# A change to a kernel

A Trainium2 kernel in raw Bass. Each change is traced through the code before it is run; then its result is given, and at the end why.

## The inputs

From the reference program:

~~~python
D_MODEL = 1024
BATCH = 1
SEQ = 512
DEPTH = 1
N_MEM = 256
D_MIX = D_MODEL
D_HYENA = D_MIX // 2
HYENA_GROUPS = 8
HYENA_ORDER = 2
D_MLSTM = D_MIX - D_HYENA
MLSTM_HEADS = 4
MLSTM_HEAD_DIM = D_MLSTM // MLSTM_HEADS
MLSTM_CHUNK = 64
FILTER_BANDS = 16
FILTER_EMB = 1 + 2 * FILTER_BANDS
FILTER_HIDDEN = 64
FILTER_DIRS = 2
FILTER_CH = HYENA_ORDER * FILTER_DIRS * D_HYENA
FILTER_OUT_SCALE = 0.05
DECAY_TARGET = 1e-2
SHORT_DECAY_PCT = 0.3
LONG_DECAY_PCT = 1.5
XATTN_HEADS = 4
XATTN_HEAD_DIM = D_MODEL // XATTN_HEADS
D_FF = 4 * D_MODEL
EPS = 1e-6
HY_COLS = (HYENA_ORDER + 1) * D_HYENA
ML_QK_COLS = 2 * D_MLSTM
ML_GATE_COLS = 4 * MLSTM_HEADS
D_IN_PROJ = HY_COLS + ML_QK_COLS + 2 * D_MLSTM + ML_GATE_COLS
DEPTH_2 = 2
CONV_WIDTH = 512
CONV_K = 3
SWA_HEADS = 8
SWA_KV_HEADS = 2
SWA_HEAD_DIM = 64
WINDOW = 128
SWA_BLOCK = 128
GLA_HEADS = 4
GLA_DK = 64
GLA_DV = 128
GLA_GATE_RANK = 16
GLA_GATE_TAU = 16.0
GLA_CHUNK = 64
MLA_HEADS = 4
MLA_Q_RANK = 256
MLA_NOPE = 64
def setup_inputs(seed=0):
    out = dict(first_inputs(seed))
    for name, value in second_inputs(seed + 1).items():
        if name != "x":
            out[name + "_2"] = value
    return out
def setup_inputs(seed=0):
    import zlib
    import numpy as np
    out = dict(_drawn_inputs(seed))
    spreads = {}
    factors = {'hy_filt_freq1': 8.0,
     'hy_filt_freq2': 8.0,
     'hy_norm_g': 4.785,
     'ml_conv_b': 5.215,
     'ml_norm_g': 4.918,
     'norm_x_g': 8.0,
     'norm_mem_g': 8.0,
     'norm_ff_g': 3.277,
     'ev_sinks_2': 8.0,
     'od_gla_b_gate_2': 7.186,
     'od_gla_norm_g_2': 8.0,
     'od_mla_q_norm_g_2': 8.0,
     'od_mla_kv_norm_g_2': 8.0}
    for name, (base, spread) in spreads.items():
        noise = np.random.default_rng([zlib.crc32(name.encode()), seed]).standard_normal(out[name].shape)
        drawn = base * np.exp(spread * noise) if base else spread * noise
        out[name] = jnp.asarray(drawn.astype(out[name].dtype))
    for name, factor in factors.items():
        out[name] = (out[name] * factor).astype(out[name].dtype)
    return out
~~~

## The kernel

This version passes the check below. Parts that the changes do not touch are left out, as marked.

~~~python
import math
from contextlib import ExitStack
import numpy as _np
import concourse.bass as bass
from concourse import mybir
P = 128
T = 512
D = 1024
KT = D // P
HALF = T // 2
HALVES = slice(0, HALF), slice(HALF, T)
N_MEM = 256
D_ML = 512
# ... lines 14 to 16 left out
PANEL = KT * PANEL_COLS
# ... lines 18 to 20 left out
W_SCALE = 1024.0
DESCALE = 1.0 / W_SCALE
# ... lines 23 to 48 left out
class Ring:
    def __init__(self, banks, done, free):
        self.banks, self.done, self.free, self.n, self.at = banks, done, free, 0, {}
    def take(self, key):
        assert key not in self.at, key
        self.at[key] = self.n
        self.n += 1
        return self.banks[self.at[key] % len(self.banks)]
    def bank(self, key):
        return self.banks[self.at[key] % len(self.banks)]
    def freed_sem(self, key):
        return self.free[self.at[key] % len(self.free)]
# ... lines 61 to 64 left out
    def freed_at(self, key):
        return self.at[key] // len(self.banks) + 1
# ... lines 67 to 69 left out
def build(nc, x_in, mem_in, weights, params, small_w, const, dft, y_out):
    with ExitStack() as ctx:
        def sb(name, *shape):
            return ctx.enter_context(nc.sbuf_tensor(name, [P, *shape], F32))
        sems = {}
        def sem(name):
            if name not in sems:
                sems[name] = ctx.enter_context(nc.semaphore(name))
            return sems[name]
        psum_a = [ctx.enter_context(nc.psum_tensor(f"psum_a{i}", [P, 512], F32)) for i in range(4)]
        psum_b = [ctx.enter_context(nc.psum_tensor(f"psum_b{i}", [P, 512], F32)) for i in range(3)]
        psum_den = ctx.enter_context(nc.psum_tensor("psum_den", [P, 512], F32))
        A = Ring(psum_a, sem("a_done"), [sem(f"a_free{i}") for i in range(4)])
        B = Ring(psum_b, sem("b_done"), [sem(f"b_free{i}") for i in range(3)])
        G = Ring(psum_b + [psum_den], sem("g_done"), [sem(f"g_free{i}") for i in range(4)])
        X = sb("X", KT, T)
        U = sb("U", KT, T)
        MIX = sb("MIX", KT, T)
        def parts(region, tiles, width):
            return region.bitcast(F16).rearrange("p (l k t) -> p l k t", l=2, k=tiles)
        U16 = parts(U[:, :, :].rearrange("p a b -> p (a b)"), KT, T)
        MIX16 = parts(MIX[:, :, :].rearrange("p a b -> p (a b)"), KT, T)
# ... lines 92 to 101 left out
        EPS = sb("EPS", 2)
        TABLE = sb("TABLE", 1)
        ARENA_N = 20800
        ARENA = sb("ARENA", ARENA_N)
        def par(name, j=0, p=P):
            return PAR[0:p, PARAM[name][0] + j:PARAM[name][0] + j + 1]
# ... lines 108 to 110 left out
        ident, ones, ones_wide = con("ident"), con("ones")[:, 0:P], con("ones")
# ... lines 112 to 114 left out
            def take(self, *shape):
                n = int(_np.prod(shape))
                v = ARENA[:, self.at:self.at + n]
                self.at += n
                assert self.at <= ARENA_N, self.at
                if len(shape) == 2:
                    v = v.rearrange("p (a b) -> p a b", a=shape[0])
                if len(shape) == 3:
                    v = v.rearrange("p (a b c) -> p a b c", a=shape[0], b=shape[1])
                return v
        m = Arena()
# ... lines 126 to 138 stand in the diff
        HD = m.take(4, T)
        ZSP = m.take(4, T)
# ... lines 141 to 150 left out
        EVEN = U[:, 4:8, :]
        token_tile = lambda tt: slice(HALF * (tt % 2) + tt // 2, HALF * (tt % 2 + 1), 2)
# ... lines 153 to 188 left out
        BC = m.take(2, T)
# ... lines 190 to 199 left out
        CQ, CKV, KR = VML[:, 0:2, :], VML[:, 2:3, :], VML[:, 3:4, :]
# ... lines 201 to 204 left out
        LG = m.take(2, T)
# ... lines 206 to 250 left out
                self.low_steps = [(("low", c), tiles) for c, tiles in chunks] + both
                self.high_steps = both + [(("high", c), tiles) for c, tiles in chunks]
# ... lines 253 to 275 left out
        def _(pe):
            def reuse(R, key):
                bank = R.take(key)
                if R.uses_before(key):
                    pe.wait_ge(R.freed_sem(key), R.uses_before(key))
                return bank
# ... lines 282 to 297 left out
            def project_panel(name, q, rhs, width=T, first_wait=None, inside=None, after=None, home=None):
                w, g = panel(home)
                panel_of[name, q] = g
                w = w.rearrange("p l (k c) -> p l k c", k=KT)
                for pair in (((0, 1),) if first_wait else ((0,), (1,))):
                    banks = {m: reuse(A, (name, 2 * q + m)) for m in pair}
                    for kt in range(KT):
                        if first_wait:
                            first_wait(kt)
                        for m in pair:
                            last = product(banks[m][:, 0:width], lambda l: w[:, l, kt, m * P:(m + 1) * P],
                                           lambda l: rhs[:, l, kt, 0:width], kt == 0, kt == KT - 1)
                            if kt == KT - 1:
                                last.then_inc(A.done, 1)
                        if inside and kt == KT // 2 - 1:
                            inside(pair[0])
                    if after:
                        after(pair[0])
                released[g] = A.done, A.n
            def rows_panel(name, q, src, row_tiles, after=None):
                w, g = panel()
                panel_of[name, q] = g
                w = w.rearrange("p l (k c) -> p l k c", k=KT)
                for tt in range(row_tiles):
                    bank = reuse(A, (name, q, tt))
                    for kt in range(KT):
                        last = product(bank[:, 0:PANEL_COLS], lambda l: src[:, l, kt, tt * P:(tt + 1) * P],
                                       lambda l: w[:, l, kt, :], kt == 0, kt == KT - 1)
                    last.then_inc(A.done, 1)
                    if after:
                        after(tt)
                released[g] = A.done, A.n
# ... lines 330 to 409 left out
            def mean_sum(name, half):
# ... lines 411 to 413 left out
                for kt in (KT - 2, KT - 1):
                    key = x_tile(name, kt, half)
                    pe.wait_ge(A.freed_sem(key), A.freed_at(key))
# ... lines 417 to 475 left out
            rows_panel("v1", 0, U16, 4)
# ... lines 477 to 482 left out
            for j in range(4):
# ... lines 484 to 494 stand in the diff
            for h in range(4):
                for d in range(2):
                    bank = reuse(A, ("m_bcast", h, d))
                    nc.tensor.matmul(bank[:, :], ident[0:64, row_of(d, h):row_of(d, h) + 1].to_broadcast([64, P]),
                                     ROWS[0:64, 5, :], start=True, stop=True).then_inc(A.done, 1)
# ... lines 500 to 503 left out
                in_tile(3 * h + 1)
# ... lines 505 to 528 stand in the diff
                    pe.wait_ge(sem(f"{name}_squared"), h + 1)
                    last = nc.tensor.matmul(bank[0:64, :], sel(h), sq(h), start=h == 0, stop=h == heads - 1)
                last.then_inc(R.done, 1)
            def head_roots(name, heads, rows, back, R=A):
                pe.wait_ge(sem(f"{name}_inverse"), 1)
                for h in range(heads):
                    bank = reuse(R, ("rn", name, h))
                    nc.tensor.matmul(bank[:, :], back(h), rows, start=True, stop=True).then_inc(R.done, 1)
            one_row = lambda h: selcol[:, 63 - h:127 - h]
            row_back = lambda h: ident[0:64, h:h + 1].to_broadcast([64, P])
# ... lines 539 to 548 left out
            def turn_z(o):
                for tt in range(4):
                    bank = reuse(B, ("zt", o, tt))
                    for ct in range(4):
                        if tt == 0 and o == 1:
                            pe.wait_ge(sem("z_gated"), ct + 1)
                        if tt == 0 and o == 0:
                            pe.wait_ge(A.freed_sem(("in", ct)), A.freed_at(("in", ct)))
                        last = nc.tensor.transpose(bank[:, ct * P:(ct + 1) * P], HY[:, ct, token_tile(tt)], ident)
# ... lines 558 to 574 left out
                    if kt:
                        last.then_inc(A.done, 1)
# ... lines 577 to 589 stand in the diff
                transform("spec", o, 1, (HS, HD))
                if o == 0:
# ... lines 592 to 600 left out
            def out_tile(j, tiles):
                if len(out_panels) <= j // 2:
                    w, g = panel()
                    panel_of.setdefault("out", g)
                    out_panels.append((w.rearrange("p l (k c) -> p l k c", k=KT), g))
# ... lines 606 to 612 stand in the diff
                        last.then_inc(A.done, 1)
                        released[g] = A.done, A.at["out", j] + 1
            out_tile(0, range(4, 8))
            head_sums("hy", 4, lambda h: PR[h], lambda ct: half[:, 62 - 2 * ct:126 - 2 * ct])
            out_tile(1, range(4, 8))
            out_tile(2, range(4, 8))
            head_roots("hy", 4, ZT[0:64, 0, :], lambda ct: gback[:, ct, :], B)
# ... lines 620 to 622 left out
            tile_list["out"] = [(("out", j), j, slice(0, T), j // 2 if j % 2 else None) for j in range(4)]
            project("out", 8, MIX16, tail="x", middle=lambda: norm_sum("mem", 0), first=2)
# ... lines 625 to 630 left out
            def row_turns(R, b):
                pe.wait_ge(sem(f"{R.name}_prob"), b + 1)
                for n, grp in enumerate(R.trans(b)):
# ... lines 634 to 637 left out
            def row_program(R, score, meanwhile=None):
# ... lines 639 to 647 left out
                pe.wait_ge(B.freed_sem(key), B.freed_at(key))
            project_panel("km", 0, MEM16, N_MEM, first_wait=low_whole("mem"), home=IN_ARENA[0])
# ... lines 650 to 658 left out
            def xa_scores(h):
                for key in [("km", 2 * h + n) for n in range(2)] + [("qx", 2 * h + n) for n in range(2)]:
                    pe.wait_ge(A.freed_sem(key), A.freed_at(key))
                row_scores(XA, h, score_xa)
            def xa_outputs(h):
                for mt in range(2):
                    pe.wait_ge(A.freed_sem(("vm", h, mt)), A.freed_at(("vm", h, mt)))
                key = ("xa", "t", h, 1)
                pe.wait_ge(B.freed_sem(key), B.freed_at(key))
# ... lines 668 to 673 left out
            project_panel("qx", 0, U16, first_wait=low_whole("x"))
# ... lines 675 to 693 left out
            def copied(name):
                return lambda kt: pe.wait_ge(A.freed_sem((name, kt)), A.freed_at((name, kt)))
            project("xo", 8, MIX16, first_wait=copied("ox"), tail="ff")
            def mlp(M):
# ... lines 698 to 753 left out
                end = len(M.high_steps) - 2
# ... lines 755 to 967 left out
        def when_free(eng, R, key):
            eng.wait_ge(R.freed_sem(key), R.freed_at(key))
        def when_done(eng, R, key):
            eng.wait_ge(R.done, R.done_at(key))
        BIAS = {"ln_mix0": "mix_b0", "ln_ffn0": "ffn_b0", "ln_mix1": "mix_b1", "ln_ffn1": "ffn_b1"}
# ... lines 973 to 979 left out
        def _(act):
            steps = [0]
            def link(ins):
                steps[0] += 1
                ins.then_inc(sem("act_step"), 1)
                act.wait_ge(sem("act_step"), steps[0])
# ... lines 986 to 1007 left out
            def high(ready, n, out, src, signal, bias=None):
                act.wait_ge(ready, n)
                if bias is None:
                    nc.scalar.activation(out, src, ACT.Copy).then_inc(sem(signal), 1)
                else:
                    nc.scalar.activation(out, src, ACT.Identity, bias=bias).then_inc(sem(signal), 1)
# ... lines 1014 to 1026 left out
            def copy_out(R, key, out, src, func=ACT.Copy, scale=1.0):
                when_done(act, R, key)
                nc.scalar.activation(out, src, func, scale=scale).then_inc(R.freed_sem(key), 1)
            def root_rows(name, out, n, R=B):
                key = ("ss", name)
                when_done(act, R, key)
                nc.scalar.activation(out, R.bank(key)[0:64, :], ACT.Sqrt, bias=EPS[0:64, 0:1], scale=1.0 / n).then_inc(R.freed_sem(key), 1)
# ... lines 1034 to 1070 left out
            def first_tiles(M, j, half=None):
                cols, ext = (slice(0, T), ()) if half is None else (HALVES[half], (half,))
                for m in range(2):
                    key = (M.name, M.ups[0], j, m) + ext
                    when_done(act, A, key)
                    nc.scalar.activation(TS[:, 2 * (j % 2) + m, cols], A.bank(key)[:, 0:cols.stop - cols.start],
                                         ACT.Silu if M.gated else ACT.Relu, scale=DESCALE).then_inc(A.freed_sem(key), 1)
            def hidden_high(M, j):
                for m in range(2):
# ... lines 1080 to 1083 left out
                    nc.scalar.activation(G16[:, 0, 2 * j + m, :], GF[:, 2 * (j % 2) + m, :], ACT.Copy).then_inc(sem(f"hidden_high_{M.name}"), 1)
# ... lines 1085 to 1102 left out
            def layer_norm(name, meanwhile=None):
                n = NORMS_LN.index(name)
                root_table()
                for half in range(2):
# ... lines 1107 to 1112 left out
                    for kt in range(KT):
                        x, bias = in_x(kt, half), par(BIAS[name], kt)
                        if name == "ln_ffn1":
                            high(sem(f"gained_{name}"), 8 * half + kt + 1, U[:, kt, HALVES[half]], x, "y_ready", bias)
                        elif kt % 2:
                            high(sem(f"biased_{name}"), 4 * half + kt // 2 + 1, U16[:, 0, kt, HALVES[half]], x, f"high_{name}")
                        else:
                            act.wait_ge(sem(f"gained_{name}"), 8 * half + kt + 1)
                            nc.scalar.activation(U16[:, 0, kt, HALVES[half]], x, ACT.Identity, bias=bias)
                            nc.scalar.activation(x, x, ACT.Identity, bias=bias).then_inc(sem(f"high_{name}"), 1)
# ... lines 1123 to 1140 left out
            def conv_tile(j):
                return HY[:, j, :] if j < 12 else QK[:, j - 12, :]
# ... lines 1143 to 1145 left out
            def centre_tap(j):
                when_done(act, A, ("in", j))
                nc.scalar.activation(conv_tile(j), A.bank(("in", j))[:, :], ACT.Identity, bias=par("conv_b", j),
                                     scale=par("conv_w1", j)).then_inc(sem("centre_tap"), 1)
            def sine(n):
                act.wait_ge(sem("sine_arg"), n + 1)
                nc.scalar.activation((SINE[0:64, 2, :], HID[0:64, :])[n], SINE[0:64, 0, :], ACT.Sin).then_inc(sem("sine"), 1)
# ... lines 1153 to 1159 stand in the diff
            centre_tap(13)
            when_free(act, A, ("gate", 1))
            link(nc.scalar.activation(ROWS[0:64, 2, :], ROWS[0:64, 1, :], ACT.Abs))
            link(nc.scalar.activation(ROWS[0:64, 2, :], ROWS[0:64, 2, :], ACT.Exp, scale=-1.0))
            nc.scalar.activation(ROWS[0:64, 2, :], ROWS[0:64, 2, :], ACT.Ln, bias=1.0).then_inc(sem("softplus"), 1)
# ... lines 1165 to 1173 left out
            sine(0)
            v1_copy(0)
# ... lines 1176 to 1184 stand in the diff
                    act.wait_ge(sem("decay_arg"), 6 * h + n + 1)
                else:
                    when_free(act, A, ("m_bcast", h, d))
                span = slice(j * P, T) if d == 0 else slice(0, (j + 1) * P)
                nc.scalar.activation(EXPW[:, d, span], EXPW[:, d, span], ACT.Exp, scale=-1.0).then_inc(sem("decay"), 1)
# ... lines 1190 to 1192 left out
            for h in range(4):
# ... lines 1194 to 1199 left out
                for n in range(4, 8):
                    decay_exp(h, n)
# ... lines 1202 to 1212 stand in the diff
                    copy_out(B, ("zt", o, tt), ZT[:, tt, :], B.bank(("zt", o, tt))[:, :])
            def even_copies(what, o, kt):
                for part in range(2):
# ... lines 1216 to 1218 left out
                        when_free(act, A, ("spec", 0, kt, part, 1))
                    key = (what, o, kt, part, 0)
# ... lines 1221 to 1236 stand in the diff
                if o == 0:
                    used(("og", 1))
                    turned(1)
            for ct in range(4):
                act.wait_ge(sem("z_gated"), 5 + ct)
                nc.scalar.activation(PR[ct], HY[:, ct, :], ACT.Square).then_inc(sem("hy_squared"), 1)
            root_rows("hy", ZT[0:64, 1, :], 64)
            for ct in range(4):
                key = ("rn", "hy", ct)
                high(B.freed_sem(key), B.freed_at(key), MIX16[:, 0, ct, :], HY[:, ct, :], "hy_high")
            act.wait_ge(sem("hy_low"), 4)
# ... lines 1248 to 1284 left out
            def ox_high(h):
                for j in (2 * h, 2 * h + 1):
                    when_done(act, A, ("ox", j))
                    nc.scalar.activation(MIX16[:, 0, j, :], A.bank(("ox", j))[:, :], ACT.Copy).then_inc(sem("high_ox"), 1)
# ... lines 1289 to 1320 left out
            def output_high(name, tiles, first):
                for j in range(tiles):
                    when_done(act, A, (name, j))
                    nc.scalar.activation(MIX16[:, 0, first + j, :], A.bank((name, j))[:, :], ACT.Copy).then_inc(sem(f"high_{name}"), 1)
# ... lines 1325 to 1382 left out
            for t in range(2):
                ready = nc.scalar.activation(BC[:, t, :], LG[:, t, :], ACT.Abs)
            link(ready)
            for t in range(2):
                ready = nc.scalar.activation(BC[:, t, :], BC[:, t, :], ACT.Exp, scale=-1.0)
# ... lines 1388 to 1412 left out
            for n in range(3):
                src, scale = (CQ[:, n, :], 1 / 16) if n < 2 else (CKV[:, 0, :], 128 ** -0.5)
# ... lines 1415 to 1481 left out
        def _(dve):
            steps = [0]
            def link(ins):
                steps[0] += 1
                ins.then_inc(sem("dve_step"), 1)
                dve.wait_ge(sem("dve_step"), steps[0])
# ... lines 1488 to 1500 left out
            def low(ready, n, out, src, high_part, signal):
                dve.wait_ge(sem(ready), n)
                nc.vector.tensor_tensor(out, src, high_part, ALU.subtract).then_inc(sem(signal), 1)
# ... lines 1504 to 1515 left out
            def norm(name, src, out, gain):
                first, second = arrivals(name)
# ... lines 1518 to 1535 left out
            def arrivals(name):
# ... lines 1537 to 1542 left out
                else:
                    for key, kt, cols, q in tile_list[source]:
                        def add(key=key, kt=kt, cols=cols, q=q):
# ... lines 1546 to 1566 left out
            def inverse_rows(name, out, src, R=B):
                when_free(dve, R, ("ss", name))
                nc.vector.reciprocal(out, src).then_inc(sem(f"{name}_inverse"), 1)
# ... lines 1570 to 1585 left out
            def row_max(R, b):
# ... lines 1587 to 1590 left out
                for s in range(R.banks):
# ... lines 1592 to 1597 left out
                    else:
# ... lines 1599 to 1604 left out
                        ins = nc.vector.scalar_tensor_tensor(out=out, in0=src, scalar=R.scale, in1=mask, op0=ALU.mult, op1=ALU.add)
# ... lines 1606 to 1633 left out
            def mlp(M, scaled=None):
                def hidden(j, half=None):
                    cols, ext = (slice(0, T), ()) if half is None else (HALVES[half], (half,))
                    n = cols.stop - cols.start
                    for m in range(2):
# ... lines 1639 to 1651 left out
                        else:
                            ins = nc.vector.tensor_tensor(g, ts, ts, ALU.mult)
# ... lines 1654 to 1686 left out
            nc.vector.tensor_scalar(taps, taps, DESCALE, None, ALU.mult).then_inc(sem("taps_scaled"), 1)
# ... lines 1688 to 1698 left out
            def conv(j):
# ... lines 1700 to 1704 left out
                nc.vector.scalar_tensor_tensor(out=y[:, 0:T - 1], in0=bank[:, 1:T], scalar=par("conv_w2", j), in1=y[:, 0:T - 1],
                                               op0=ALU.mult, op1=ALU.add).then_inc(A.freed_sem(("in", j)), 1)
# ... lines 1707 to 1731 left out
            nc.vector.tensor_tensor_scan(ROWS[0:32, 5, :], ROWS[0:32, 0, :], ROWS[0:32, 0, :], 0.0, ALU.max, ALU.max).then_inc(sem("max_rows"), 1)
# ... lines 1733 to 1738 left out
            nc.vector.tensor_tensor(ROWS[0:64, 2, :], ROWS[0:64, 4, :], ROWS[0:64, 5, :], ALU.add).then_inc(sem("m_rows"), 1)
# ... lines 1740 to 1744 left out
            def sine_arg(n):
# ... lines 1746 to 1752 left out
                link(nc.vector.tensor_scalar(k, k, magic, None, ALU.subtract))
                for c in (c1, c2, c3):
                    link(nc.vector.scalar_tensor_tensor(out=arg, in0=k, scalar=-c, in1=arg, op0=ALU.mult, op1=ALU.add))
# ... lines 1756 to 1759 left out
            when_done(dve, B, "a_cols")
            nc.vector.tensor_copy(AS[:, :, :], B.bank("a_cols")[:, 0:256].rearrange("p (a b) -> p a b", a=4)).then_inc(B.freed_sem("a_cols"), 1)
            when_free(dve, B, "a_cols")
            spans = (lambda j: slice(j * P, T), lambda j: slice(0, (j + 1) * P))
            def decay_arg(h, n):
                j, d = n // 2, n % 2
                key = ("m_bcast", h, d)
                if j == 0:
                    when_done(dve, A, key)
                nc.vector.tensor_scalar(EXPW[:, d, spans[d](j)], A.bank(key)[:, spans[d](j)], AS[:, j, 32 * d + h:32 * d + h + 1], 0.0,
                                        ALU.subtract, ALU.max).then_inc(sem("decay_arg") if j < 3 else A.freed_sem(key), 1)
            for h in range(4):
                decay_arg(h, 0)
                decay_arg(h, 1)
# ... lines 1774 to 1780 stand in the diff
                    nc.vector.scalar_tensor_tensor(out=PROB[:, 4 * d + j, spans[d](j)], in0=B.bank(("ml_s", h, j))[:, spans[d](j)],
                                                   scalar=P ** -0.5, in1=EXPW[:, d, spans[d](j)], op0=ALU.mult, op1=ALU.mult)\
# ... lines 1783 to 1798 left out
            def taps(o, tt):
# ... lines 1800 to 1802 left out
                nc.vector.tensor_tensor(HS[:, tt, :], f, b, ALU.add).then_inc(sem("taps"), 1)
                nc.vector.tensor_tensor(HD[:, tt, :], f, b, ALU.subtract).then_inc(sem("taps"), 1)
            def filter_windows(o, numbers):
                for n in numbers:
                    tt, d = divmod(n, 2)
                    key, R = ("filt", o, tt, d), filter_ring(o, tt, d)
                    when_done(dve, R, key)
# ... lines 1810 to 1812 left out
                    nc.vector.tensor_tensor(PR[2 * (tt % 2) + d], R.bank(key)[:, :], window, ALU.mult).then_inc(R.freed_sem(key), 1)
                    if d and tt:
# ... lines 1815 to 1843 stand in the diff
                        h = (HC, HSN)[part]
# ... lines 1845 to 1849 left out
                    when_done(dve, A, odd)
                    e = EVEN[:, 2 * kt + part, :]
                    nc.vector.tensor_tensor(minus, e, A.bank(odd)[:, :], ALU.subtract)
                    nc.vector.tensor_tensor(plus, e, A.bank(odd)[:, :], ALU.add).then_inc(A.freed_sem(odd), 1)
            def multiply(o, kt):
                when_free(dve, A, ("spec", o, kt, 1, 1))
                for sign in range(2):
# ... lines 1857 to 1868 left out
                    nc.vector.tensor_tensor(YC[tile], PR[0], PR[1], ALU.subtract).then_inc(sem("product"), 1)
                    dve.wait_ge(sem("sine_parts"), 4 * o + n + 1)
                    nc.vector.tensor_tensor(YS[tile], PR[2], PR[3], ALU.add).then_inc(sem("product"), 1)
            def mirror(o, kt):
                dve.wait_ge(sem("product"), 8 * o + 4 * kt + 4)
                for y, h in ((YC, HC), (YS, HSN)):
# ... lines 1875 to 1887 stand in the diff
                dve.wait_ge(sem("sine_parts"), 4 * o + 2)
# ... lines 1889 to 1895 left out
                for ct in range(4):
                    key = ("y", o, ct)
                    when_done(dve, A, key)
# ... lines 1899 to 1901 left out
                    nc.vector.scalar_tensor_tensor(out=z, in0=z, scalar=par(f"skip{o}", ct),
                                                   in1=A.bank(key)[:, :].rearrange("p (a t) -> p a t", a=2),
                                                   op0=ALU.mult, op1=ALU.add).then_inc(A.freed_sem(key), 1)
                if o == 0:
                    dve.wait_ge(sem("mirrored"), 2)
                    filter_windows(1, range(3, 8))
                    used(("og", 1))
# ... lines 1909 to 1913 left out
            first, second = arrivals("x")
# ... lines 1915 to 1927 left out
            def km_low(q):
                for j in (2 * q, 2 * q + 1):
                    dve.wait_ge(sem("high_km"), j + 1)
                    nc.vector.scalar_tensor_tensor(out=KM16[:, 1, j, :], in0=A.bank(("km", j))[:, 0:N_MEM], scalar=DESCALE,
                                                   in1=KM16[:, 0, j, :], op0=ALU.mult, op1=ALU.subtract).then_inc(A.freed_sem(("km", j)), 1)
            def qx_low(q):
                for j in (2 * q, 2 * q + 1):
                    dve.wait_ge(sem("high_qx"), j + 1)
                    nc.vector.scalar_tensor_tensor(out=QX16[:, 1, j, :], in0=A.bank(("qx", j))[:, :], scalar=DESCALE,
                                                   in1=QX16[:, 0, j, :], op0=ALU.mult, op1=ALU.subtract).then_inc(A.freed_sem(("qx", j)), 1)
# ... lines 1938 to 2080 left out
            def mla_query(h):
                key = ("mq", h)
                when_done(dve, A, key)
                turned(QM[0:96, h, :], A.bank(key), cos, slice(0, 96)).then_inc(sem("mla_q_parts"), 1)
# ... lines 2085 to 2089 left out
                nc.vector.tensor_tensor(QM[rows, h, :], QM[rows, h, :], MU[rows, :], ALU.add).then_inc(sem("mla_q_ready"), 1)
# ... lines 2091 to 2102 left out
            nc.vector.reciprocal(RINV[0:64, :], ROOT[0:64, :]).then_inc(sem("lat_inverse"), 1)
# ... lines 2104 to 2138 left out
            when_done(dve, A, ("go", 3))
            row_max(MLA, 2)
            row_norm(MLA, 1)
            inverse_rows("gla", RINV[0:64, :], ROOT[0:64, :], G)
# ... lines 2143 to 2145 left out
            for h in range(4):
                scale_rows(("rn", "gla", h), OGL[:, h, :], OGL[:, h, :], par("gla_norm"))
            row_norm(MLA, 3)
            for h in range(4):
                low("gla_high", h + 1, MIX16[:, 1, h, :], OGL[:, h, :], MIX16[:, 0, h, :], "gla_low")
# ... lines 2151 to 2155 left out
        @block.gpsimd
        def _(pool):
# ... lines 2158 to 2163 stand in the diff
                ins.then_inc(sem("pool_step"), 1)
                pool.wait_ge(sem("pool_step"), steps[0])
            def norm_low(name, src, parts16, halves=None):
                for half in (range(n_pieces(name)) if halves is None else halves):
                    for kt in range(KT):
                        pool.wait_ge(sem(f"high_{name}"), 8 * half + kt + 1)
                        out, high_part = parts16[:, 1, kt, HALVES[half]], parts16[:, 0, kt, HALVES[half]]
                        nc.gpsimd.tensor_tensor(out, src(kt, half), high_part, ALU.subtract).then_inc(sem(f"low_{name}"), 1)
            for kt in range(KT):
                pool.wait_ge(sem("high_mix"), kt + 1)
                nc.gpsimd.tensor_tensor(U16[:, 1, kt, HALVES[0]], in_qk(kt, 0), U16[:, 0, kt, HALVES[0]], ALU.subtract).then_inc(sem("low_mix0"), 1)
            pool.wait_ge(sem("tables_landed"), 16)
            for h in range(4):
                for n in range(8):
                    j, d = n // 2, n % 2
                    if d == 0:
                        pool.wait_ge(sem("prob_raw"), 4 * h + j + 1)
                    else:
# ... lines 2182 to 2197 stand in the diff
                    nc.gpsimd.tensor_tensor(HY[:, ct, :], HY[:, ct, :], HY[:, 4 + 4 * o + ct, :], ALU.mult).then_inc(sem("z_gated"), 1)
            def mlp(M):
                for n in range(2 * M.groups):
                    pool.wait_ge(sem(f"hidden_high_{M.name}"), n + 1)
                    nc.gpsimd.tensor_tensor(G16[:, 1, n, :], GF[:, n % 4, :], G16[:, 0, n, :], ALU.subtract)\
# ... lines 2203 to 2211 left out
            def sum_x(name, half):
                out = ROOT[:, HALVES[half]]
                for kt in range(KT - 2):
                    when_free(pool, A, x_tile(name, kt, half))
                    if kt:
                        ins = nc.gpsimd.tensor_tensor(out, in_x(0, half) if kt == 1 else out, in_x(kt, half), ALU.add)
# ... lines 2218 to 2286 left out
def _down_panels(w):
    n = w.shape[0] // 512
    low, high = [[w[512 * c:512 * c + 512, h:h + 512].reshape(4, P, 512).transpose(1, 0, 2).reshape(P, PANEL) for c in range(n)] for h in (0, 512)]
# ... lines 2290 to 2338 left out
    for name, key, layer in (("norm_mix", "norm_mix_g", 0), ("norm_x", "norm_x_g", 0), ("norm_mem", "norm_mem_g", 0),
                             ("norm_ff", "norm_ff_g", 0), ("hy_norm", "hy_norm_g", 0), ("ml_norm", "ml_norm_g", 0),
                             ("mix_g0", "ln_mix_g_2", 0), ("mix_g1", "ln_mix_g_2", 1), ("mix_b0", "ln_mix_b_2", 0),
                             ("mix_b1", "ln_mix_b_2", 1), ("ffn_g0", "ln_ffn_g_2", 0), ("ffn_g1", "ln_ffn_g_2", 1),
                             ("ffn_b0", "ln_ffn_b_2", 0), ("ffn_b1", "ln_ffn_b_2", 1), ("gla_b", "od_gla_b_gate_2", 0),
                             ("gla_norm", "od_gla_norm_g_2", 0), ("q_norm", "od_mla_q_norm_g_2", 0),
# ... lines 2345 to 2359 left out
    for name, key in (("filt_b1", "hy_filt_b1"), ("filt_f1", "hy_filt_freq1"),
                      ("filt_b2", "hy_filt_b2"), ("filt_f2", "hy_filt_freq2")):
# ... lines 2362 to 2435 left out
~~~

## The check

Each version is built for the chip and then run in the instruction-level simulator with its race detector on. The run must end, and the outputs must be finite and agree with the reference within bounds. A version can fail by a data race, a semaphore race, a deadlock, NaN or inf, wrong values, a read of memory that it has not written, or a refusal by the build. The simulator fills memory that was never written with NaN and refuses most reads of bytes that still belong to an earlier tile. The race detector takes semaphore waits and drains, with what follows from them, as order. Queue order serves between TensorE's matmuls and transposes, except in the row-tile case below; on another engine it does not order a compute instruction's write after an earlier compute instruction's read, whatever the distance. It also counts as data races, when nothing orders them, two engines on one PSUM bank and 32-partition quadrant, reads included; two matmuls from different row tiles of one tiling mode into one bank and quadrant; and two Pool instructions in which different Q7 cores both read or both write the same 16 partitions, the cores being counted from each operand's start partition. A wait on an engine's compute instruction covers its earlier compute instructions. Most reads of SBUF or PSUM bytes last written under another tensor's name are refused, padding included.

## Change 1, to the kernel above

~~~diff
--- before.py
+++ after.py
@@ -126,13 +126,18 @@
         HY = m.take(12, T)
         after_hy = m.at
         QK = m.take(8, T)
-        V1 = m.take(4, D_ML)
+        V1 = m.take(4, 4 * (P + 1)).rearrange("p t (h c) -> p t h c", h=4)
         OG = m.take(4, T)
-        ROWS = m.take(7, T)
+        GUARD = m.take(4, 64)
+        DEN = m.take(4, 8)
+        SUMS = m.take(2, 16)
+        ROWS = m.take(6, T)
         AS = m.take(4, 64)
         EXPW = m.take(2, T)
         SINE = m.take(3, T)
         PROB = MIX
+        slot_of = lambda n: (0, n) if n < 4 else (1, 7 - n)
+        HT = lambda tt: QK[:, 4:8, (3 - tt) * P:(4 - tt) * P]
         m = Arena(after_hy)
         HC = m.take(4, T)
         HSN = m.take(4, T)
@@ -484,11 +489,15 @@
                 last = nc.tensor.transpose(bank[:, j * 64:(j + 1) * 64], ROWS[0:64, 0, j * P:(j + 1) * P], ident[0:64, 0:64])
             last.then_inc(B.done, 1)
             rows_panel("v1", 1, U16, 4)
+            pe.wait_ge(sem("m_rows"), 1)
+            bank = reuse(B, "m_cols")
+            for j in range(4):
+                last = nc.tensor.transpose(bank[:, j * 64:(j + 1) * 64], ROWS[0:64, 2, j * P:(j + 1) * P], ident[0:64, 0:64])
+            last.then_inc(B.done, 1)
             pe.wait_ge(sem("qk_ready"), 8)
+            pe.wait_ge(sem("ones_column"), 1)
             selcol = con("selcol")
             row_of = lambda d, h: 32 * d + h
-            key_order = ((0, 1, 2, 3), (3, 2, 1, 0))
-            spans = (lambda j: slice(j * P, T), lambda j: slice(0, (j + 1) * P))
             def ml_score(h, j):
                 bank = reuse(B, ("ml_s", h, j))
                 nc.tensor.matmul(bank[:, :], QK[:, 4 + h, j * P:(j + 1) * P], QK[:, h, :], start=True, stop=True).then_inc(B.done, 1)
@@ -505,24 +514,27 @@
                 in_tile(3 * h + 2)
                 if h == 0:
                     pe.wait_ge(A.freed_sem(("v1", 1, 3)), A.freed_at(("v1", 1, 3)))
-                for d in range(2):
-                    bank = reuse(A, ("ml_num", h, d))
-                    for n, j in enumerate(key_order[d]):
+                for n in range(8):
+                    d, t = slot_of(n)
+                    if n % 3 == 0:
+                        bank = reuse(A, ("ml_num", h, n // 3))
+                    c = (P + 1) * (n % 3)
+                    keys = range(t + 1) if d == 0 else range(3, t - 1, -1)
+                    for j in keys:
                         pe.wait_ge(sem("prob_ready"), 8 * h + (2 * j + 1 if d == 0 else 8))
-                        r = row_of(d, h)
-                        nc.tensor.matmul(psum_den[0:64, spans[d](j)], selcol[:, 63 - r:127 - r], PROB[:, 4 * d + j, spans[d](j)],
-                                         start=h + d + n == 0, stop=h == 3 and d == 1 and n == 3, skip_group_check=True)
-                        last = nc.tensor.matmul(bank[:, spans[d](j)], V1[:, j, h * P:(h + 1) * P], PROB[:, 4 * d + j, spans[d](j)],
-                                                start=n == 0, stop=n == 3)
-                    last.then_inc(A.done, 1)
-            project_panel("og", 0, U16)
-            pe.wait_ge(sem("den_inverse"), 1)
-            for h in range(4):
-                for d in range(2):
-                    bank = reuse(A, ("rd", h, d))
-                    nc.tensor.matmul(bank[:, :], ident[0:64, row_of(d, h):row_of(d, h) + 1].to_broadcast([64, P]),
-                                     ROWS[0:64, 1, :], start=True, stop=True).then_inc(A.done, 1)
-            project_panel("og", 1, U16)
+                        last = nc.tensor.matmul(bank[:, c:c + P + 1], PROB[:, 4 * d + j, t * P:(t + 1) * P], V1[:, j, h, :],
+                                                start=j == keys[0], stop=j == keys[-1])
+                    if n % 3 == 2 or n == 7:
+                        last.then_inc(A.done, 1)
+            rows_panel("og", 0, U16, 4)
+            rows_panel("og", 1, U16, 4)
+            def ml_turns():
+                for h in range(4):
+                    pe.wait_ge(sem("ml_scaled"), h + 1)
+                    bank = reuse(B, ("rn", "ml", h))
+                    for tt in range(4):
+                        last = nc.tensor.transpose(bank[:, tt * P:(tt + 1) * P], HT(tt)[:, h, :], ident)
+                    last.then_inc(B.done, 1)
             def head_sums(name, heads, sq, sel, R=B):
                 bank = reuse(R, ("ss", name))
                 for h in range(heads):
@@ -577,13 +589,12 @@
             turn_z(0)
             pe.wait_ge(sem("sine"), 2)
             filters(0, range(8))
-            head_sums("ml", 4, lambda h: EVEN[:, h, :], one_row)
             pe.wait_ge(sem("fdft_landed"), 16)
             for o in range(2):
                 pe.wait_ge(B.freed_sem(("zt", o, 3)), B.freed_at(("zt", o, 3)))
                 transform("zspec", o, 0, (ZT, ZT))
                 if o == 0:
-                    head_roots("ml", 4, ROWS[0:64, 3, :], row_back)
+                    ml_turns()
                 pe.wait_ge(sem("taps"), 8 * (o + 1))
                 transform("spec", o, 0, (HS, HD))
                 transform("zspec", o, 1, (ZT, ZT))
@@ -606,7 +617,10 @@
                 w, g = out_panels[j // 2]
                 bank = A.bank(("out", j)) if ("out", j) in A.at else reuse(A, ("out", j))
                 for kt in tiles:
-                    pe.wait_ge(sem("hy_low" if kt < 4 else "ml_low"), kt % 4 + 1)
+                    if kt < 4:
+                        pe.wait_ge(sem("hy_low"), kt + 1)
+                    else:
+                        pe.wait_ge(B.freed_sem(("rn", "ml", kt - 4)), B.freed_at(("rn", "ml", kt - 4)))
                     last = product(bank[:, :], lambda l: w[:, l, kt, (j % 2) * P:(j % 2 + 1) * P], lambda l: MIX16[:, l, kt, :],
                                    kt == 4, kt == 3)
                     if kt == 3:
@@ -1153,7 +1167,7 @@
             def v1_copy(q):
                 for tt in range(4):
                     key = ("v1", q, tt)
-                    copy_out(A, key, V1[:, tt, q * 256:(q + 1) * 256], A.bank(key)[:, 0:256], scale=DESCALE)
+                    copy_out(A, key, V1[:, tt, 2 * q:2 * q + 2, 0:P], A.bank(key)[:, 0:256].rearrange("p (a b) -> p a b", a=2), scale=DESCALE)
                 used(("v1", q))
             split(3)
             centre_tap(12)
@@ -1176,9 +1190,8 @@
             sine(1)
             for tt in range(4):
                 key = ("v1", 1, tt)
-                copy_out(A, key, V1[:, tt, 256:512], A.bank(key)[:, 0:256], scale=DESCALE)
-            act.wait_ge(sem("m_rows"), 1)
-            nc.scalar.activation(ROWS[0:64, 6, :], ROWS[0:64, 2, :], ACT.Exp, scale=-1.0).then_inc(sem("guard"), 1)
+                copy_out(A, key, V1[:, tt, 2:4, 0:P], A.bank(key)[:, 0:256].rearrange("p (a b) -> p a b", a=2), scale=DESCALE)
+            copy_out(B, "m_cols", GUARD[:, :, :], B.bank("m_cols")[:, 0:256].rearrange("p (a b) -> p a b", a=4), ACT.Exp, -1.0)
             def decay_exp(h, n):
                 j, d = n // 2, n % 2
                 if j < 3:
@@ -1202,11 +1215,21 @@
                 for j in (3 * h + 1, 3 * h + 2):
                     centre_tap(j)
                     in_used(j)
-                for d in range(2):
-                    copy_out(A, ("ml_num", h, d), QK[:, 4 * d + h, :], A.bank(("ml_num", h, d))[:, :])
-            for j in range(4):
-                copy_out(A, ("og", j), OG[:, j, :], A.bank(("og", j))[:, :], ACT.Sigmoid, DESCALE)
-                if j == 1:
+                for k, n in enumerate((3, 3, 2)):
+                    key = ("ml_num", h, k)
+                    when_done(act, A, key)
+                    slots = A.bank(key)[:, 0:n * (P + 1)].rearrange("p (s c) -> p s c", s=n)
+                    for d in range(2):
+                        first, end = max(3 * k, 4 * d), min(3 * k + n, 4 * d + 4)
+                        if first < end:
+                            out = QK[:, 4 * d + h, (first - 4 * d) * P:(end - 4 * d) * P].rearrange("p (s c) -> p s c", c=P)
+                            nc.scalar.activation(out, slots[:, first - 3 * k:end - 3 * k, 0:P], ACT.Copy)
+                    nc.scalar.activation(DEN[:, h, 3 * k:3 * k + n], slots[:, :, P], ACT.Copy).then_inc(A.freed_sem(key), 1)
+            for q in range(2):
+                for tt in range(4):
+                    key = ("og", q, tt)
+                    copy_out(A, key, OG[:, tt, q * 256:(q + 1) * 256], A.bank(key)[:, 0:256], ACT.Sigmoid, DESCALE)
+                if q == 0:
                     used(("og", 0))
             def turned(o):
                 for tt in range(4):
@@ -1221,16 +1244,21 @@
                     copy_out(A, key, EVEN[:, 2 * kt + part, :], A.bank(key)[:, :])
             turned(0)
             root_table()
-            for h in range(4):
-                act.wait_ge(sem("ml_gated"), h + 1)
-                nc.scalar.activation(EVEN[:, h, :], QK[:, h, :], ACT.Square).then_inc(sem("ml_squared"), 1)
-            root_rows("ml", ROWS[0:64, 2, :], P)
+            for tt in range(4):
+                act.wait_ge(sem("ml_gated"), tt + 1)
+                for h in range(4):
+                    ready = nc.scalar.activation(EVEN[:, tt, h * P:(h + 1) * P], HT(tt)[:, h, :], ACT.Square,
+                                                 accum_out=SUMS[:, 0, 4 * h + tt:4 * h + tt + 1])
+            link(ready)
+            nc.scalar.activation(SUMS[:, 1, :], SUMS[:, 0, :], ACT.Sqrt, bias=EPS[:, 0:1], scale=1.0 / P).then_inc(sem("ml_root"), 1)
             for o in range(2):
                 even_copies("zspec", o, 0)
                 if o == 0:
                     for h in range(4):
                         key = ("rn", "ml", h)
-                        high(A.freed_sem(key), A.freed_at(key), MIX16[:, 0, 4 + h, :], QK[:, h, :], "ml_high")
+                        when_done(act, B, key)
+                        nc.scalar.activation(MIX16[:, 0, 4 + h, :], B.bank(key)[:, :], ACT.Identity, scale=par("ml_norm", h))\
+                            .then_inc(sem("ml_high"), 1)
                 even_copies("spec", o, 0)
                 even_copies("zspec", o, 1)
                 even_copies("spec", o, 1)
@@ -1774,7 +1802,7 @@
                 for n in range(8):
                     j, d = n // 2, n % 2
                     if h and n == 0:
-                        when_done(dve, A, ("ml_num", h - 1, 1))
+                        when_done(dve, A, ("ml_num", h - 1, 2))
                     if d == 0:
                         when_done(dve, B, ("ml_s", h, j))
                     dve.wait_ge(sem("decay"), 8 * h + n + 1)
@@ -1815,29 +1843,45 @@
                         taps(o, tt - 1)
                     if n == 7:
                         taps(o, 3)
-            when_done(dve, A, ("ml_num", 3, 1))
-            dve.wait_ge(sem("guard"), 1)
-            link(nc.vector.tensor_scalar(ROWS[0:64, 1, :], psum_den[0:64, :], -1.0, None, ALU.mult))
-            link(nc.vector.tensor_tensor(ROWS[0:64, 1, :], psum_den[0:64, :], ROWS[0:64, 1, :], ALU.max))
-            link(nc.vector.tensor_tensor(ROWS[0:64, 1, :], ROWS[0:64, 1, :], ROWS[0:64, 6, :], ALU.max))
-            nc.vector.reciprocal(ROWS[0:64, 1, :], ROWS[0:64, 1, :]).then_inc(sem("den_inverse"), 1)
-            for h in range(4):
-                for d in range(2):
-                    key = ("rd", h, d)
-                    when_done(dve, A, key)
-                    when_free(dve, A, ("ml_num", h, d))
-                    nc.vector.tensor_tensor(QK[:, 4 * d + h, :], A.bank(key)[:, :], QK[:, 4 * d + h, :], ALU.mult).then_inc(A.freed_sem(key), 1)
+            when_free(dve, B, "m_cols")
+            when_free(dve, A, ("ml_num", 3, 2))
+            inverse_den = SUMS[:, :, :].rearrange("p a b -> p (a b)").rearrange("p (a b) -> p a b", a=4)
+            link(nc.vector.tensor_scalar(inverse_den, DEN[:, :, :], -1.0, None, ALU.mult))
+            link(nc.vector.tensor_tensor(DEN[:, :, :], DEN[:, :, :], inverse_den, ALU.max))
+            guard = GUARD[:, :, :].rearrange("p t r -> p r t")
+            nc.vector.tensor_tensor(DEN[:, :, 0:4], DEN[:, :, 0:4], guard[:, 0:4, :], ALU.max)
+            link(nc.vector.tensor_tensor(DEN[:, :, 4:8], DEN[:, :, 4:8], guard[:, 32:36, ::-1], ALU.max))
+            link(nc.vector.reciprocal(inverse_den, DEN[:, :, :]))
+            for tt in range(4):
+                for h in range(4):
+                    v = QK[:, h, tt * P:(tt + 1) * P]
+                    last = nc.vector.tensor_scalar(v, v, inverse_den[:, h, tt:tt + 1], None, ALU.mult)
+                link(last)
+                for h in range(4):
+                    out = HT(tt)[:, h, :]
+                    last = nc.vector.scalar_tensor_tensor(out=out, in0=out, scalar=inverse_den[:, h, 7 - tt:8 - tt],
+                                                          in1=QK[:, h, tt * P:(tt + 1) * P], op0=ALU.mult, op1=ALU.add)
+                last.then_inc(sem("ml_mixed"), 1)
             used(("og", 0))
             filter_windows(0, range(8))
             def scale_rows(key, out, src, gain, R=A):
                 when_done(dve, R, key)
                 nc.vector.scalar_tensor_tensor(out=out, in0=src, scalar=gain, in1=R.bank(key)[:, :], op0=ALU.mult, op1=ALU.mult)\
                     .then_inc(R.freed_sem(key), 1)
-            def ml_norm():
+            def ml_scale():
+                dve.wait_ge(sem("ml_root"), 1)
+                link(nc.vector.reciprocal(SUMS[:, 0, :], SUMS[:, 1, :]))
                 for h in range(4):
-                    scale_rows(("rn", "ml", h), QK[:, h, :], QK[:, h, :], par("ml_norm", h))
+                    for tt in range(4):
+                        v = HT(tt)[:, h, :]
+                        last = nc.vector.tensor_scalar(v, v, SUMS[:, 0, 4 * h + tt:4 * h + tt + 1], None, ALU.mult)
+                    last.then_inc(sem("ml_scaled"), 1)
+            def ml_low():
                 for h in range(4):
-                    low("ml_high", h + 1, MIX16[:, 1, 4 + h, :], QK[:, h, :], MIX16[:, 0, 4 + h, :], "ml_low")
+                    key = ("rn", "ml", h)
+                    dve.wait_ge(sem("ml_high"), h + 1)
+                    nc.vector.scalar_tensor_tensor(out=MIX16[:, 1, 4 + h, :], in0=B.bank(key)[:, :], scalar=par("ml_norm", h),
+                                                   in1=MIX16[:, 0, 4 + h, :], op0=ALU.mult, op1=ALU.subtract).then_inc(B.freed_sem(key), 1)
             def butterflies(what, o, kt):
                 for part in range(2):
                     if what == "spec":
@@ -1875,13 +1919,11 @@
                     nc.vector.tensor_tensor(h[:, kt, :], y[kt], y[2 + kt], ALU.add)
                     last = nc.vector.tensor_tensor(h[:, 2 + kt, :], y[kt], y[2 + kt], ALU.subtract)
                 last.then_inc(sem("mirrored"), 1)
-            dve.wait_ge(sem("ml_gated"), 4)
+            ml_scale()
             for o in range(2):
                 butterflies("zspec", o, 0)
                 if o == 0:
-                    inverse_rows("ml", ROWS[0:64, 3, :], ROWS[0:64, 2, :])
-                    ml_norm()
-                    dve.wait_ge(sem("ml_low"), 4)
+                    ml_low()
                 dve.wait_ge(sem("taps"), 8 * (o + 1))
                 butterflies("spec", o, 0)
                 multiply(o, 0)
@@ -2158,6 +2200,7 @@
             pool.memset(ones_wide, 1.0).then_inc(sem("ones_set"), 1)
             pool.memset(EPS[:, 0:1], 1e-6).then_inc(sem("eps_set"), 1)
             pool.memset(EPS[:, 1:2], 1e-5).then_inc(sem("eps_set"), 1)
+            pool.memset(V1[:, :, :, P], 1.0).then_inc(sem("ones_column"), 1)
             steps = [0]
             def link(ins):
                 steps[0] += 1
@@ -2182,16 +2225,15 @@
                         when_free(pool, B, ("ml_s", h, j))
                     tile = PROB[:, 4 * d + j, j * P:(j + 1) * P]
                     nc.gpsimd.tensor_tensor(tile, tile, con("causal01") if d == 0 else con("anti01"), ALU.mult).then_inc(sem("prob_ready"), 1)
-            for h in range(4):
-                when_free(pool, A, ("rd", h, 1))
-                link(nc.gpsimd.tensor_tensor(QK[:, h, :], QK[:, h, :], QK[:, 4 + h, :], ALU.add))
-                when_free(pool, A, ("og", h))
-                if h == 3:
+            for tt in range(4):
+                when_free(pool, A, ("og", 1, tt))
+                if tt == 3:
                     pool.dma_start(U[:, 0:4, :], dft[:, 0:2048].rearrange("p (a b) -> p a b", a=4)).then_inc(sem("fdft_landed"), 16)
-                nc.gpsimd.tensor_tensor(QK[:, h, :], QK[:, h, :], OG[:, h, :], ALU.mult).then_inc(sem("ml_gated"), 1)
+                pool.wait_ge(sem("ml_mixed"), tt + 1)
+                nc.gpsimd.tensor_tensor(HT(tt), HT(tt), OG[:, tt, :].rearrange("p (a b) -> p a b", a=4), ALU.mult).then_inc(sem("ml_gated"), 1)
             for o in range(2):
                 if o == 0:
-                    pool.wait_ge(sem("ml_low"), 4)
+                    when_free(pool, B, ("rn", "ml", 3))
                     pool.dma_start(IDFT[:, :, :, :], dft[:, 2048:4096].rearrange("p (a b c) -> p a b c", a=2, b=2)).then_inc(sem("idft_landed"), 16)
                 for ct in range(4):
                     when_free(pool, A, ("y", o, ct))
~~~

### Trace

1. The hunks in order.
   - Arena: V1 becomes [4, 4, 129]; GUARD, DEN and SUMS are new; ROWS shrinks to 6 rows; `slot_of` and `HT` are added.
   - PE: an `m_cols` transpose goes into ring B, with waits on `m_rows` and `ones_column`. `ml_num` becomes three A banks per head. `og` becomes row panels. `ml_turns` replaces `head_sums` and `head_roots` for "ml". The `out` tiles wait on B frees.
   - ACT: v1 copies into 129-wide rows, an exp copy to GUARD, `ml_num` copies split by slot, `og` sigmoid by rows, and squares with `accum_out` into SUMS.
   - DVE: denominators per token in DEN, their inverse in SUMS, `ml_mixed`, `ml_scale`, `ml_low`.
   - Pool: a memset of the ones column, gating per token tile, and the IDFT DMA wait moved.

2. Space. HY 6144 + QK 4096 + V1 2064 + OG 2048 + GUARD 256 + DEN 32 + SUMS 32 + ROWS 3072 + AS 256 + EXPW 1024 + SINE 1536 = 20560 floats, against `ARENA_N = 20800`. It fits. The second arena puts HC and HSN over QK, then HD and ZSP if they follow directly. HD would cover V1's first 2048 floats, and ZSP V1's last 16 plus most of OG. Later views are left out.

3. Do three groups in one bank disturb each other? Slot columns start at 0, 129 and 258 and end at 387, inside 512. Each slot's chain runs from `start=j == keys[0]` to `stop=j == keys[-1]` before the next opens. The Trainium skill's PSUM page says that a first matmul clears bits, not data, over the whole bank. Finished slots keep their sums. For n = 0 the keys are (0), for n = 3 they are 0..3, for n = 4 (d = 1, t = 3) only 3, and for n = 7 they are 3, 2, 1, 0. The spans match causal and anti-causal use.

4. Counts for `ml_num`. Takes happen at n = 0, 3, 6 and increments at n = 2, 5, 7: three of each. On ACT, k = 1 covers slots 3..5. For d = 0 it writes QK[h] columns 384..512, and for d = 1 QK[4+h] columns 0..256. For k = 2, `max(6, 4)` to `min(8, 8)` writes columns 256..512. DEN gets 3 + 3 + 2 = 8 values. Backward tile t sits at column block 3 - t, which is what `HT` reads.

5. Could ACT overwrite QK[h] while a score still reads it, now that k = 0 needs only keys 0..2? No `ml_score` stands in the `ml_num` loop, which covers scores issued earlier, since matmuls complete in program order. The exact placement of the scores is in an omitted part, but it is ahead of `in_tile(3 * h + 1)` if they serve this head. PROB reuse is held by `when_done(dve, A, ("ml_num", h - 1, 2))`.

6. Ring A has one more take per head. `ml_num(h, 2)` reuses the bank taken four before it, and the next head's first `m_bcast` now needs `in_tile(3h + 2)` freed. The DVE `conv` placement between heads is left out, so nothing is settled against it.

7. GUARD. `m_cols` transposes ROWS row 2 after `m_rows`, and ACT copies it with Exp and scale -1. The view `[p, r, t]` gives rows 0..3 for forward heads; `guard[:, 32:36, ::-1]` gives t = 3, 2, 1, 0 for slots 4..7. The order agrees with `slot_of`. DVE waits on `m_cols` freed and `("ml_num", 3, 2)` freed, which cover GUARD, DEN and the QK copies. The two half-wide max instructions touch disjoint columns, and the link on the second covers the first before `reciprocal`.

8. SUMS has two lives. First: `inverse_den = SUMS[:, :, :]` flattened and viewed as [4, 8], so inverse (h, slot) is at flat 8h + slot. DVE reads it in four trips:
   - tt = 0: flat 8h and 8h + 7.
   - tt = 1: flat 8h + 1 and 8h + 6.
   - tt = 3: flat 8h + 3 and 8h + 4, through `inverse_den[:, h, 7 - tt:8 - tt]`.
   
   Each trip ends with `last.then_inc(sem("ml_mixed"), 1)`.

9. Second life: ACT writes `accum_out=SUMS[:, 0, 4 * h + tt:4 * h + tt + 1]`, flat 4h + tt. In its first trip, tt = 0, the writes hit flat 0, 4, 8 and 12. Flat 4 is inverse (0, slot 4) and flat 12 is inverse (1, slot 4), both read by DVE only at tt = 3. The bytes overlap.

10. Is that write ordered after the DVE trip tt = 3? ACT's wait is `act.wait_ge(sem("ml_gated"), tt + 1)`, value 1. Pool raises it after `pool.wait_ge(sem("ml_mixed"), tt + 1)`, also value 1. That covers DVE only through its first trip. Pool's `when_free(pool, A, ("og", 1, tt))` is raised by ACT itself and carries nothing from these DVE trips.

11. Does another ACT wait reach DVE's last trip? ACT's `og` copies wait on PE products of U16. PE after the head loop waits on panels and A frees, and the `ml_num` and `og` frees come from ACT. `turned(0)` waits on B done for `zt`. PE's `turn_z(0)` waits on `("in", ct)` frees from `conv`, earlier on DVE, and on banks last held by `ml_s`, freed by the PROB writes, also before the denominators. `filters(0, range(8))`, whose frees come from DVE `filter_windows` after the mix, is issued after `turn_z(0)`. The bodies of `used` and `root_table` are left out; the printed calls concern panel use and the table. No printed line closes the question.

12. Value effect: if ACT comes early, slot 4 of heads 0 and 1 becomes a sum of squares instead of an inverse. Timing may hide this, since ACT has the `zt` copies ahead. The race detector judges by order, so late arrival does not help. Even at ACT trip tt = 1, flat 5 and 13 (slot 5, read at DVE tt = 2) have only `ml_mixed` 2 behind them.

13. Remaining places. EVEN is written after ACT has seen every `og` product done, so U16's low half is free. The DFT load waits on `("og", 1, 3)` freed. `ml_scale` waits on `ml_root`, behind all squares and the linked accumulators, and rewrites SUMS[0] after ACT's root read. `ml_turns` puts one B increment per head, and `ml_low` frees that bank after ACT's `ml_high`. ACT and DVE therefore read each bank in turn. The IDFT load waits on the last of those frees.

14. The counts, layout and arithmetic hold where printed. The fault is the reuse of SUMS: ACT's accumulator writes to flat 4 and 12 at tt = 0 have no order after DVE's reads at tt = 3. It needs no particular schedule to be reported. The extra ring take and the reversed view are lesser doubts. The forecast is a data race on SUMS between ACT and DVE.

Verdict before the run: it fails with a data race (chance of passing: 8 in 100).

### Result

The version failed with a data race.

~~~text
RaceCondition: Single-core race (core 0)
WRITE(ARENA) without proper synchronization with prior op READ(ARENA) which is DVE instruction #204, but this WRITE is only synchronized with DVE instructions through #183.
Prior Instruction I-14927 : DVE TensorScalarPtr wait:S[dve_step]>=43 out=[dt.float32@ARENA_set+8192:[[20800, 128], [1, 128]]] in=[dt.float32@ARENA_set+8192:[[20800, 128], [1, 128]], dt.float32@ARENA_set+14644:[[20800, 128], [1, 1]], dt.float32@ARENA_set+6528:[[20800, 128], [1, 128]]] op0=AluOpType.mult reverse0=False op1=AluOpType.add reverse1=False apply_transpose=False is_tensor_scalar_addr=False is_scalar_tensor_tensor=True is_tensor_tensor_scan=False negate_second_output=False 
Current Instruction I-12692 : ACT Activation out=[dt.float32@U_set+2176:[[4096, 128], [1, 128]], dt.float32@ARENA_set+14644:[[20800, 128], [1, 1]]] in=[dt.float32@ARENA_set+9088:[[20800, 128], [1, 128]], 0, 1, 0] func=ActivationFunctionType.Square 
~~~

## Trying a fix

Steps 9 and 10 found this fault. Offset 14644 is SUMS flat 4; DVE instruction #204 is the first accumulation of trip tt = 3, 21 past #183, where `ml_mixed` 1 stands. The inverse must leave SUMS before ACT's accumulator writes; DEN can hold it without moving the arena.

~~~diff
--- before.py
+++ after.py
@@ -1852,13 +1852,13 @@
             nc.vector.tensor_tensor(DEN[:, :, 0:4], DEN[:, :, 0:4], guard[:, 0:4, :], ALU.max)
             link(nc.vector.tensor_tensor(DEN[:, :, 4:8], DEN[:, :, 4:8], guard[:, 32:36, ::-1], ALU.max))
-            link(nc.vector.reciprocal(inverse_den, DEN[:, :, :]))
+            link(nc.vector.reciprocal(DEN[:, :, :], DEN[:, :, :]))
             for tt in range(4):
                 for h in range(4):
                     v = QK[:, h, tt * P:(tt + 1) * P]
-                    last = nc.vector.tensor_scalar(v, v, inverse_den[:, h, tt:tt + 1], None, ALU.mult)
+                    last = nc.vector.tensor_scalar(v, v, DEN[:, h, tt:tt + 1], None, ALU.mult)
                 link(last)
                 for h in range(4):
                     out = HT(tt)[:, h, :]
-                    last = nc.vector.scalar_tensor_tensor(out=out, in0=out, scalar=inverse_den[:, h, 7 - tt:8 - tt],
+                    last = nc.vector.scalar_tensor_tensor(out=out, in0=out, scalar=DEN[:, h, 7 - tt:8 - tt],
                                                           in1=QK[:, h, tt * P:(tt + 1) * P], op0=ALU.mult, op1=ALU.add)
                 last.then_inc(sem("ml_mixed"), 1)
~~~

SUMS now holds only the negated sums, last read by the first maximum, which precedes every `ml_mixed` increment; ACT's writes follow the first one. DEN keeps the inverses, and no printed line writes it by name afterwards. The in-place reciprocal is elementwise and linked. No offset or semaphore count changes. The remaining risk is a second fault that this one hid, most likely where left-out arena views cover DEN, SUMS or OG, or in the ring A order of `conv`. Chance of passing: 77 in 100.

The patched version passed the check.

The run confirms that the patch cures the race and that no second fault of the check was hidden behind it; the patched version was not run on a chip. It adds no wait and gives up no overlap, space or part of the change. The name `inverse_den` is left on a view that now holds only the negated sums. The printed code shows no other place to mend. The forecast's remaining risk rested on left-out views and on `conv`, and did not come true.

## Why change 1 failed

The rule comes from the check: an ACT write needs order after every earlier DVE read of the same bytes, and a wait on `ml_gated` 1 carries DVE only through its first trip.

Before the change the two uses had separate storage. The inverse denominators stood in ROWS row 1, the squares went to EVEN without an accumulator, their sums went to PSUM, and the root went to ROWS row 2.

A chip has the same missing order. The Trainium skill's architecture overview calls unsynced access to the same memory a real hazard. An early ACT would put a sum of squares where DVE expects an inverse; that was not run.

The trace in hindsight. The verdict of the trace was right. Steps 8 to 10 decided it, and they hold: the flat layout, the overlap at flat 4, and an order that reaches only DVE's first trip. Step 12 adds flat 5 and 13 at ACT's tt = 1. These are the same fault, and the patched version lacks it too, because its inverses stand in DEN.

Step 11 rested on the omitted bodies of `used` and `root_table`; the message settles that nothing there carried ACT's order as far as #204. Steps 2, 5 and 6 left doubts on later arena views, score placement and ring order. The patched version keeps those lines and passes, so they hold in the simulator.

To carry over. When a change gives one scratch buffer two uses on different engines, map both index layouts to flat offsets, and check for each loop trip that the new writer's waits, directly or through other engines, cover the last trip that reads that offset.
